# A change to a kernel

A Trainium2 kernel in raw Bass. Each change is traced through the code before it is run; then its result is given, and at the end why.

## The inputs

From the reference program:

~~~python
D_MODEL = 1024
BATCH = 1
SEQ = 256
DEPTH = 2
HEAD_DIM = 64
N_HEADS_A = 8
N_HEADS_B = 8
WIDTH_AB = (N_HEADS_A + N_HEADS_B) * HEAD_DIM
IN_AB = 3 * WIDTH_AB + N_HEADS_B
DILATED_CONFIGS = ((128, 1), (512, 4), (2048, 16))
ROPE_THETA = 500000.0
ROPE_DIM = HEAD_DIM // 4
BLOCK = 128
HGRN_EXPAND = 128
N_HEADS_C = D_MODEL // HGRN_EXPAND
HGRN_DK = HGRN_EXPAND
HGRN_DV = D_MODEL // N_HEADS_C
HGRN_CHUNK = 64
D_FF = 2816
N_EXPERTS = 8
TOP_K = 2
D_FF_EXPERT = 3584
N_EVEN = (DEPTH + 1) // 2
N_ODD = DEPTH // 2
EPS = 1e-6
kernel_name = "hybrid_dilated_fox_hgrn2_moe"
_drawn_inputs = setup_inputs
def setup_inputs(seed: int = 0) -> dict:
    key = jax.random.key(seed)
    ks = jax.random.split(key, 20)
    def w(k, shape, fan_in):
        return jax.random.normal(k, shape, jnp.float32) * fan_in ** -0.5
    def gain(k, shape):
        return 1.0 + 0.02 * jax.random.normal(k, shape, jnp.float32)
    x = jax.random.normal(ks[0], (BATCH, SEQ, D_MODEL), jnp.float32)
    offsets = jax.random.randint(ks[1], (BATCH, 1), 0, 4096, dtype=jnp.int32)
    positions = offsets + jnp.arange(SEQ, dtype=jnp.int32)[None, :]
    return {
        "x": x,
        "positions": positions,
        "norm_mix": gain(ks[2], (DEPTH, D_MODEL)),
        "norm_ffn": gain(ks[3], (DEPTH, D_MODEL)),
        "w_in_ab": w(ks[4], (N_EVEN, D_MODEL, IN_AB), D_MODEL),
        "fgate_bias": 3.0 + 0.5 * jax.random.normal(ks[5], (N_EVEN, N_HEADS_B), jnp.float32),
        "w_out_ab": w(ks[6], (N_EVEN, WIDTH_AB, D_MODEL), WIDTH_AB),
        "w_in_c": w(ks[7], (N_ODD, D_MODEL, 4 * D_MODEL), D_MODEL),
        "lower_bounds": 0.1 * jax.random.normal(ks[8], (DEPTH, D_MODEL), jnp.float32),
        "gnorm_c": gain(ks[9], (N_ODD, HGRN_DV)),
        "w_out_c": w(ks[10], (N_ODD, D_MODEL, D_MODEL), D_MODEL),
        "w_gate_ffn": w(ks[11], (N_EVEN, D_MODEL, D_FF), D_MODEL),
        "w_up_ffn": w(ks[12], (N_EVEN, D_MODEL, D_FF), D_MODEL),
        "w_down_ffn": w(ks[13], (N_EVEN, D_FF, D_MODEL), D_FF),
        "router": w(ks[14], (N_ODD, D_MODEL, N_EXPERTS), D_MODEL),
        "w_gate_moe": w(ks[15], (N_ODD, N_EXPERTS, D_MODEL, D_FF_EXPERT), D_MODEL),
        "w_up_moe": w(ks[16], (N_ODD, N_EXPERTS, D_MODEL, D_FF_EXPERT), D_MODEL),
        "w_down_moe": w(ks[17], (N_ODD, N_EXPERTS, D_FF_EXPERT, D_MODEL), D_FF_EXPERT),
        "norm_final": gain(ks[18], (D_MODEL,)),
    }
def setup_inputs(seed=0):
    import zlib
    import numpy as np
    out = dict(_drawn_inputs(seed))
    spreads = {}
    factors = {}
    for name, (base, spread) in spreads.items():
        noise = np.random.default_rng([zlib.crc32(name.encode()), seed]).standard_normal(out[name].shape)
        drawn = base * np.exp(spread * noise) if base else spread * noise
        out[name] = __import__('jax').numpy.asarray(drawn.astype(out[name].dtype))
    for name, factor in factors.items():
        out[name] = (out[name] * factor).astype(out[name].dtype)
    return out
~~~

## The kernel

This version passes the check below. Parts that the changes do not touch are left out, as marked.

~~~python
from contextlib import ExitStack
import numpy as np
import concourse.bass as bass
from concourse import mybir
ALU = mybir.AluOpType
ACT = mybir.ActivationFunctionType
F32 = mybir.dt.float32
F32R = mybir.dt.float32r
I32 = mybir.dt.int32
U32 = mybir.dt.uint32
AX_X = mybir.AxisListType.X
P = 128
SEQ = 256
T = SEQ // P
D = 1024
# ... lines 16 to 30 left out
RAW = 6
SPLIT = 3
CHUNK_F = 2048
WORK = 4
BANKS_E = 6
LEVELS = (64, 32, 16, 8, 4, 2, 1)
# ... lines 37 to 41 left out
    half = ROPE_DIM // 2
# ... lines 43 to 72 left out
class Turns:
    def __init__(self, places, beside=None):
        self.places, self.at = list(places), 0
        self.used, self.where = ({}, {}) if beside is None else (beside.used, beside.where)
    def take(self, key):
        place = self.places[self.at % len(self.places)]
        self.at += 1
# ... lines 80 to 82 left out
def trunk(nc, x, positions, norm_mix, norm_ffn, w_in_ab, fgate_bias, w_out_ab, w_in_c, lower_bounds,
# ... lines 84 to 106 left out
        for half in range(2):
# ... lines 108 to 110 left out
    C_ORDER = (2, 3, 0, 1, 4, 6, 5, 7)
# ... lines 112 to 127 left out
    enqueue_pair("c", C_ORDER[0], w_c)
    enqueue_ff(2, FG - 1)
    for c in C_ORDER[1:]:
        enqueue_pair("c", c, w_c)
    for c in range(2):
        enqueue_pair("oc", c, w_oc)
# ... lines 134 to 137 left out
    assert PER_ITEM % RAW == 0
# ... lines 139 to 142 left out
    side = Turns(range(WORK, WORK + 4), work)
    with ExitStack() as ctx:
        def sb(name, shape, dt=F32):
            return ctx.enter_context(nc.sbuf_tensor(name, shape, dt))
        sems = {}
        def sem(name):
            if name not in sems:
                sems[name] = ctx.enter_context(nc.semaphore(name))
            return sems[name]
# ... lines 152 to 167 left out
        XN = sb("XN", [P, T, D])
        raw = sb("raw", [P, RAW, CHUNK_F])
# ... lines 170 to 172 left out
        with ExitStack() as before:
            def sb1(name, shape, dt=F32):
                return before.enter_context(nc.sbuf_tensor(name, shape, dt))
            A = [sb1(f"A{i}", [P, 2048]) for i in range(5)]
# ... lines 177 to 211 left out
        S = [A[4][:, 384 * i:384 * i + 384] for i in range(SRING)]
        PARKED = [XN[:, 0, 768:1024]]
        PT = [XN[:, 0, 0:384], XN[:, 0, 384:768], XN[:, 1, 0:384]]
# ... lines 215 to 218 left out
        def bank_full(i):
            return sem(f"bank_full{i}")
        def bank_free(i):
            return sem(f"bank_free{i}")
        def evacuated(eng, key):
            b, use = work.where[key]
            eng.wait_ge(bank_free(b), use)
        def product(eng, key):
            b, use = work.where[key]
            eng.wait_ge(bank_full(b), use)
            return psum[b], b
        def product_of(key):
            b, use = work.where[key]
            return bank_full(b), use
        NLV = len(LEVELS) + 1
        def parts_of(key):
            return hi_lo[:, split_slot[key], 0, :], hi_lo[:, split_slot[key], 1, :]
        def split_high(act, key):
            n = position[key]
            act.wait_ge(full(n % RAW), 32 * (n // RAW + 1))
# ... lines 239 to 248 stand in the diff
            item_keys += [("gu", g), ("ht", g - 1)]
            if g == GE // 2:
                item_keys += [("x", 0), ("x", 1), ("selT",), ("gate",)]
        item_keys += [("ht", GE - 1)] + [("y", n) for n in range(4)]
# ... lines 253 to 286 left out
        def passes(eng, items):
            items(0)
            eng.wait_ge(sem("overflow_ready"), 1)
            more = eng.value_load(overflow[0:1, 0:1], min_val=0, max_val=1)
            with eng.If(more > 0):
                items(1)
        def filled(b):
            return bank_full(b), work.used[b]
        done_at = {}
        moe = {}
        BC, KC, QC = (A[i][:, :].rearrange("p (h q) -> p h q", h=NHC) for i in range(3))
        VC = A[3][:, :].rearrange("p (t n) -> p t n", t=T)
        SG = A[4][:, :].rearrange("p (t n) -> p t n", t=T)
        LV = arena[:, 0:2048].rearrange("p (b h q) -> p b h q", b=2, h=4)
        DL = arena[:, 2048:3072].rearrange("p (h q) -> p h q", h=4)
        AT = hbuf[:, :, :].rearrange("p a (h t q) -> p (a h) t q", h=2, t=T)
        AX_ = XN[:, 1, 512:1024].rearrange("p (h q) -> p h q", h=4)
# ... lines 304 to 309 left out
        def _(pe):
            def claim(key, turns=work):
                b, use = turns.take(key)
                if use > 1:
                    pe.wait_ge(bank_free(b), use - 1)
                return psum[b], b
            def transposed(src, name, ready):
                pe.wait_ge(*ready)
                for j in range(KD // 2):
                    ps, b = claim((name, j))
# ... lines 320 to 324 left out
                    last.then_inc(bank_full(b), 1)
                for j in range(KD // 2):
                    evacuated(pe, (name, j))
            def split(key):
                pe.wait_ge(sem("split_lo"), position[key] + 1)
                return parts_of(key)
            halves_used = [0]
            def half_used(last, key):
                halves_used[0] += 1
                last.then_inc(sem("half_used"), 1)
                done_at[key] = (sem("half_used"), halves_used[0])
# ... lines 336 to 340 left out
            def project_T_steps(name, c, out_name, turns=work):
                banks = [claim((out_name, j), turns) for j in range(2)]
                for half in range(2):
                    key = (name, c, half)
                    w = [v.rearrange("p (k n) -> p k n", k=4) for v in split(key)]
                    for j in range(4):
# ... lines 347 to 350 left out
                        if half:
                            if j % 2:
                                last.then_inc(bank_full(banks[j // 2][1]), 1)
                            if j == 3:
                                done_at[key] = filled(banks[1][1])
                        elif j == 3:
# ... lines 357 to 365 left out
            def project_steps(name, c, out_name, turns=work):
                banks = [claim((out_name, t), turns) for t in range(T)]
                for half in range(2):
                    key = (name, c, half)
                    for t, last in enumerate(token_product(key, half, [b[0][:, :] for b in banks], 0, 0)):
                        if half:
                            last.then_inc(bank_full(banks[t][1]), 1)
                            if t == T - 1:
                                done_at[key] = filled(banks[t][1])
                        elif t == T - 1:
# ... lines 376 to 383 left out
            def out_project(name, frees, sums):
                if frees:
                    pe.wait_ge(sem("acc_free"), frees)
                for c in range(2):
# ... lines 388 to 394 left out
                    done_at[key] = (sem("acc_full"), sums + 2 * c + 2)
            pe.wait_ge(sem("consts_in"), 16)
            pe.wait_ge(sem("vecs_in"), 16 * 3)
            ps, b = claim("vecs")
            nc.tensor.transpose(ps[:, 0:6 * KD], vec_rows[:, :], consts[0:6 * KD, C_ID:C_ID + 6 * KD])\
                .then_inc(bank_full(b), 1)
            transposed(XN, "mix0", (sem("xn_ready"), 2))
            def narrow_product(key, use):
                pe.wait_ge(sem("narrow_low"), use)
                ps, b = claim(key)
# ... lines 405 to 410 left out
                last.then_inc(bank_full(b), 1)
# ... lines 412 to 415 left out
            for n, name in enumerate(("qa", "ka")):
                for jj in range(2):
                    evacuated(pe, (name, jj))
                    ps, b = claim(("rot", name, jj))
                    nc.tensor.matmul(ps[:, :], perm, RAW_ROT[name][:, 2 * jj:2 * jj + 2, :],
                                     start=True, stop=True).then_inc(bank_full(b), 1)
            def scores(h):
# ... lines 423 to 427 left out
                if h == NHA:
                    for n in ("qb", "kb"):
                        for jj in range(2):
                            evacuated(pe, (n, jj))
                    pe.wait_ge(sem("fox_ready"), 1)
                ps, b = claim(("s", h), side)
# ... lines 434 to 440 left out
                last.then_inc(bank_full(b), 1)
            def probs_T(h):
                pe.wait_ge(sem("probs_ready"), h + 1)
                ps, b = claim(("p", h), side)
# ... lines 445 to 447 left out
                last.then_inc(bank_full(b), 1)
            def values(h):
                evacuated(pe, ("p", h))
                if h % NHA == 0:
                    for t in range(T):
                        evacuated(pe, ("va" if h < NHA else "vb", t))
                pair = h // 2
                if h % 2 == 0:
                    claim(("o", pair), outputs)
# ... lines 457 to 462 left out
                last.then_inc(bank_full(b) if h % 2 else sem("even_values"), 1)
# ... lines 464 to 481 left out
            for pair in range(NH // 2):
                evacuated(pe, ("o", pair))
            out_project("oab", 0, 0)
            transposed(XN, "ffn0", (sem("xn_ready"), 4))
            pe.wait_ge(sem("acc_free"), 4)
            for g in range(FG + 1):
                if g < FG:
                    banks = [claim(("gu", g, t)) for t in range(T)]
# ... lines 490 to 492 left out
                if g > 0:
                    for t in range(T):
                        evacuated(pe, ("gu", g - 1, t))
                    ps, b = claim(("ht", g - 1))
# ... lines 497 to 500 left out
                    last.then_inc(bank_full(b), 1)
                if g < FG:
                    for t, last in enumerate(token_product(("ff", g, 1), 1, [b[0][:, :] for b in banks], 0, 0)):
                        last.then_inc(bank_full(banks[t][1]), 1)
                    done_at[("ff", g, 1)] = filled(banks[1][1])
                if g > 0:
                    i = g - 1
                    w = [v.rearrange("p (f n) -> p f n", f=2) for v in split(("ff", i, 2))]
                    evacuated(pe, ("ht", i))
# ... lines 510 to 516 left out
                    done_at[("ff", i, 2)] = (sem("down_used"), i + 1)
            transposed(XN, "mix1", (sem("xn_ready"), 6))
            for c, name in ((2, "f0"), (3, "f1"), (0, "q0"), (1, "q1")):
                project_T("c", c, name)
            def c_pieces():
# ... lines 522 to 527 stand in the diff
                        for jj in range(2):
                            evacuated(pe, (f"q{half}", jj))
                        pe.wait_ge(sem("kc_ready"), 1)
                    else:
                        pe.wait_ge(sem("level_ready"), half * NLV + n)
                    kk, qq = level_operands(half, n)
                    for g in range(1 if n == 1 else 2):
                        ps, b = claim(("lv", half, n, g), side)
# ... lines 536 to 538 left out
                            else:
                                hh, t = 2 * g + i // 2, i % 2
                                lhs, rhs = kk[:, hh, P * t:P * t + P], qq[:, hh, P * t:P * t + P]
                            last = nc.tensor.matmul(ps[:, P * i:P * i + P], lhs, rhs, start=True, stop=True)
# ... lines 543 to 565 stand in the diff
            transposed(XN, "ffn1", (sem("xn_ready"), 8))
            narrow_product("router_T", 2)
            evacuated(pe, "router_T")
            ps, b = claim("router")
            for t in range(T):
                last = nc.tensor.transpose(ps[:, NE * t:NE * t + NE], logits[:, P * t:P * t + P], consts[0:NE, C_ID:C_ID + NE])
            last.then_inc(bank_full(b), 1)
            pe.wait_ge(sem("chosen_ready"), 1)
            ps, b = claim("rank")
# ... lines 575 to 580 left out
            nc.tensor.matmul(ps[:, 2 * NE:3 * NE], ones, chosen[1], start=False, stop=True).then_inc(bank_full(b), 1)
            def gather(nxt, banks):
                for h in range(2):
                    ps = banks(("x", h))
                    for k in range(4):
                        for t in range(T):
                            kk = P * (4 * h + k)
                            last = nc.tensor.matmul(ps[:, P * k:P * k + P], XN[:, t, kk:kk + P], sel[:, t, :],
# ... lines 589 to 601 left out
            for key, last in gather(0, lambda key: claim(("first",) + key)[0]):
                last.then_inc(bank_full(work.where[("first",) + key][0]), 1)
            for key in (("x", 0), ("x", 1), ("selT",), ("gate",)):
                evacuated(pe, ("first",) + key)
            pe.wait_ge(sem("acc_free"), 12)
            def item(i, par, last_item):
# ... lines 608 to 612 left out
                def ready(kind, g):
                    pe.wait_ge(sem("split_lo"), split_ready(i, kind, g, last_item))
# ... lines 615 to 664 left out
        def _(sp):
            sp.dma_start(X[:, :, :], x[0].rearrange("(t p) n -> p t n", p=P)).then_inc(sem("x_in"), 16)
            def load(n, parts):
                for off, blocks, width, stride, src in parts:
                    dst = raw[:, n % RAW, :].rearrange("p (k n) -> p k n", n=stride)
                    k0, c0 = divmod(off, stride)
                    sp.dma_start(dst[:, k0:k0 + blocks, c0:c0 + width], src).then_inc(full(n % RAW), 16)
            for n, (key, parts) in enumerate(stream):
                if n >= RAW:
                    sp.wait_ge(sem("split_lo"), n - RAW + 1)
# ... lines 675 to 679 left out
            def items(p):
                for kind, g, n in PASS_START:
                    sp.wait_ge(sem("split_lo"), p * NE * PER_ITEM + N0 + n - RAW + 1)
                    load(N0 + n, expert_parts(kind, 0, g))
                def item(i, e, last):
                    for g in range(GE):
                        for kind, gg, n in item_splits(i, g, last):
                            sp.wait_ge(sem("split_lo"), n + (N0 - RAW + 1))
# ... lines 688 to 696 left out
            for t in range(T):
                sp.wait_ge(sem("out_ready"), t + 1)
                sp.dma_start(out[0, P * t:P * t + P, :], XN[:, t, :]).then_inc(sem("out_done"), 16)
            sp.wait_ge(sem("out_done"), 16 * T)
        @block.gpsimd
        def _(pool):
            for b in range(BANKS_E):
                pool.sem_inc(sem(f"expert_free{b}"), 1)
            nc.gpsimd.memset(A[0][:, :], 0.0).then_inc(sem("queries_cleared"), 1)
            nc.gpsimd.memset(gate_rows[:, :].bitcast(F32), 0.0).then_inc(sem("gates_cleared"), 1)
            nc.gpsimd.memset(hT[:, :, :, :].bitcast(F32), 0.0).then_inc(sem("gates_cleared"), 1)
# ... lines 708 to 719 stand in the diff
            act.dma_start(vec_rows[0:2 * KD, :], norm_mix.rearrange("l (k p) -> (l k) p", p=P)).then_inc(sem("vecs_in"), 16)
            act.dma_start(vec_rows[2 * KD:4 * KD, :], norm_ffn.rearrange("l (k p) -> (l k) p", p=P)).then_inc(sem("vecs_in"), 16)
            act.dma_start(vec_rows[4 * KD:6 * KD, :], lower_bounds.rearrange("l (k p) -> (l k) p", p=P)).then_inc(sem("vecs_in"), 16)
            act.dma_start(wf, w_ab[:, 3072:3072 + NHB].rearrange("(k p) n -> p k n", p=P)).then_inc(sem("wf_in"), 16)
# ... lines 724 to 729 left out
            def norm(n, x_ready):
                act.wait_ge(*x_ready)
                for t in range(T):
                    nc.scalar.activation(XN[:, t, :], X[:, t, :], ACT.Square,
# ... lines 734 to 737 left out
                nc.scalar.activation(XN[:, 1, :], X[:, 1, :], ACT.Copy, scale=small[:, RS + 1:RS + 2])\
                    .then_inc(sem("xn_ready"), 1)
            def evacuate_T(name, g):
                for j in range(KD // 2):
                    ps, b = product(act, (name, j))
                    if g is None:
                        nc.scalar.activation(HTH[:, 2 * j:2 * j + 2, :], ps[:, :].rearrange("p (u q) -> p u q", u=2),
                                             ACT.Copy).then_inc(sem("xt_high"), 1)
                    else:
                        for kk in range(2):
                            k = 2 * j + kk
                            last = nc.scalar.activation(HTH[:, k, :], ps[:, 256 * kk:256 * kk + 256], ACT.Copy,
                                                        scale=vec_cols[:, g + k:g + k + 1])
# ... lines 751 to 754 left out
            def narrow_high(raw_, arrived):
                act.wait_ge(arrived, 16)
                nc.scalar.activation(narrow[:, 0, :, :], raw_, ACT.Copy).then_inc(sem("narrow_high"), 1)
            narrow_high(wf, sem("wf_in"))
            high("ab", 0, 0)
            evacuated(act, "vecs")
# ... lines 761 to 765 left out
            for row in (0, 32):
                nc.scalar.activation(gate_cols[row:row + NHB], onehot, ACT.Copy).then_inc(sem("onehot_placed"), 1)
            def copy_T(name, dst, scale, func=ACT.Copy):
                for j in range(2):
                    ps, b = product(act, (name, j))
                    nc.scalar.activation(dst[:, 2 * j:2 * j + 2, :], ps[:, :].rearrange("p (u q) -> p u q", u=2), func,
                                         scale=scale).then_inc(bank_free(b), 1)
# ... lines 773 to 781 left out
            nc.scalar.activation(fox[:, 3, :], fox[:, 3, :], ACT.Exp, scale=-1.0).then_inc(sem("fox_exp"), 1)
# ... lines 783 to 788 left out
            for j in range(2):
                ps, b = product(act, ("qb", j))
                both = ps[:, :].rearrange("p (u q) -> p u q", u=2)
                nc.scalar.activation(Q["b"][0:HD, 2 * j:2 * j + 2, 0, :], both[0:HD], ACT.Copy, scale=HD ** -0.5)
                nc.scalar.activation(Q["b"][HD:P, 2 * j:2 * j + 2, 1, :], both[HD:P], ACT.Copy, scale=HD ** -0.5)\
                    .then_inc(bank_free(b), 1)
# ... lines 795 to 801 left out
            def head_pair_out(pair):
                ps, b = product(act, ("o", pair))
                if pair < len(PARKED):
                    nc.scalar.activation(PARKED[pair], ps[:, 0:SEQ], ACT.Copy).then_inc(bank_free(b), 1)
                    return
                if pair == len(PARKED):
                    act.wait_ge(*done_at[("ab", 5, 1)])
                    for early in range(pair):
                        evacuated(act, ("o", early))
                        nc.scalar.activation(HTH[:, early, :], PARKED[early], ACT.Copy).then_inc(sem("out_high"), 1)
                nc.scalar.activation(HTH[:, pair, :], ps[:, 0:SEQ], ACT.Copy).then_inc(sem("out_high"), 1)
            for i in range(NH + 5):
# ... lines 814 to 823 left out
                if 2 <= i < NH + 2:
# ... lines 825 to 830 left out
                    ps, b = product(act, ("p", h))
                    nc.scalar.activation(PT[h % 3], ps[:, 0:3 * P], ACT.Copy).then_inc(bank_free(b), 1)
# ... lines 833 to 841 left out
            for g in range(FG + 1):
                if g > 0:
                    ps, b = product(act, ("ht", g - 1))
                    nc.scalar.activation(hT[:, (g - 1) % 2, 0, :], ps[:, :], ACT.Copy).then_inc(sem("hT_high"), 1)
                if g < FG - 1:
                    high("ff", g + 1, 0)
                elif g == FG - 1:
                    high("c", C_ORDER[0], 0)
                if g < FG:
                    for t in range(T):
                        ps, b = product(act, ("gu", g, t))
# ... lines 853 to 856 left out
                    else:
                        high("c", C_ORDER[0], 1)
                    high("ff", g, 2)
            high("c", C_ORDER[1], 0)
# ... lines 861 to 864 left out
            high("c", C_ORDER[1], 1)
            copy_T("f0", BC[:, 0:4, :], 1.0, ACT.Sigmoid)
            high("c", C_ORDER[2], 0)
            high("c", C_ORDER[2], 1)
            copy_T("f1", BC[:, 4:8, :], 1.0, ACT.Sigmoid)
            high("c", C_ORDER[3], 0)
            high("c", C_ORDER[3], 1)
            copy_T("q0", QC[:, 0:4, :], P ** -0.5)
            high("c", C_ORDER[4], 0)
            act.wait_ge(sem("f_ready"), 1)
            nc.scalar.activation(BC[:, :, :], BC[:, :, :], ACT.Ln).then_inc(sem("logf_ready"), 1)
            high("c", C_ORDER[4], 1)
            copy_T("q1", QC[:, 4:8, :], P ** -0.5)
            high("c", C_ORDER[5], 0)
            def gates(c):
                for t in range(T):
                    ps, b = product(act, (f"g{c}", t))
                    nc.scalar.activation(SG[:, t, 512 * c:512 * c + 512], ps[:, :], ACT.Silu).then_inc(bank_free(b), 1)
            def beside_level(step):
                chunk = {2: (C_ORDER[5], 1), 4: (C_ORDER[6], 0), 6: (C_ORDER[6], 1), 8: (C_ORDER[7], 0), 10: (C_ORDER[7], 1)}
                if step in chunk:
                    high("c", *chunk[step])
                if step in (12, 14, 16):
# ... lines 888 to 893 stand in the diff
                nc.scalar.activation(head_ms, head_ms, ACT.Sqrt).then_inc(sem("head_rms"), 1)
            for half in range(2):
                for n in range(1, NLV + 1):
                    act.wait_ge(sem("delta_ready"), half * NLV + n)
                    if n >= 3:
                        act.wait_ge(*done_at[("level", half, n - 2)])
                    elif half == 1:
                        act.wait_ge(*done_at[("level", 0, NLV - (1 if (NLV - n) % 2 else 0))])
                    for r in range(2):
                        width = P if n == 1 else LEVELS[n - 2]
                        dst, src = (v.rearrange("p h (m side z) -> p (h m) side z", side=2, z=width)[:, :, r, :]
# ... lines 905 to 916 stand in the diff
            def high_e(kind, g, slot, value, arrived, free_wait):
                act.wait_ge(full(slot), arrived)
                act.wait_ge(*free_wait)
                nc.scalar.activation(e_split(kind, g)[0], raw[:, slot, :], ACT.Copy).then_inc(sem("split_hi"), 1)
            def raw_place(n0, i):
                n = N0 + n0
                return n % RAW, i * (32 * PER_ITEM // RAW) + 32 * (n // RAW + 1)
            def pass_start(p, which):
                for kind, g, n in which:
                    slot, arrived = raw_place(n, NE * p)
                    if p == 0 and g == 0:
                        wait = done_at[("oc", (kind + 1) // 2, (kind + 1) % 2)]
                    elif p == 0:
                        wait = (sem("acc_full"), 8)
                    elif kind == 0:
                        wait = (sem("expert_half_used"), GE * NE * p + g - 1)
                    elif kind == 1:
# ... lines 934 to 943 left out
            def place_x(par, wait):
                for h in range(2):
                    ps = wait(("x", h))
                    nc.scalar.activation(XE[:, par, 0, 4 * h:4 * h + 4, :], ps[:, :].rearrange("p (k q) -> p k q", k=4),
                                         ACT.Copy).then_inc(sem("xe_high"), 1)
                ps = wait(("selT",))
                return nc.scalar.activation(selT[:, par, :], ps[:, 0:T * P], ACT.Copy)
            b = work.where[("first", "selT")][0]
            place_x(0, lambda key: product(act, ("first",) + key)[0]).then_inc(bank_free(b), 1)
            pass_start(0, PASS_START[2:])
            def item(i, par, last):
# ... lines 955 to 957 left out
                def split_step(g, which):
                    for (kind, gg, n), (_, _, n0) in zip(item_splits(i, g, last), item_splits(0, g, last)):
# ... lines 960 to 964 left out
                        elif kind == 1:
                            wait = e_full(("gu", gg - 2), i)
                        elif gg >= 2:
# ... lines 968 to 971 left out
                for g in range(GE + 1):
                    if g > 0:
                        nc_ = there(("ht", g - 1))
                        nc.scalar.activation(hT[:, (g - 1) % 2, 0, 0:256], nc_[:, 0:256], ACT.Copy)\
# ... lines 976 to 984 left out
                for c in range(2):
                    nc.scalar.activation(ye[:, 512 * c:512 * c + 512], ybank[c][:, :], ACT.Copy,
                                         scale=slot_gate[:, par:par + 1]).then_inc(sem("ye_ready"), 1)
# ... lines 988 to 999 left out
        def _(dve):
            count = [0]
            def link(ins):
                count[0] += 1
                ins.then_inc(sem("dve_chain"), 1)
                dve.wait_ge(sem("dve_chain"), count[0])
            def norm(n):
# ... lines 1007 to 1012 left out
                nc.vector.tensor_scalar(XN[:, 0, :], X[:, 0, :], small[:, RS:RS + 1], None, ALU.mult)\
                    .then_inc(sem("xn_ready"), 1)
            highs = [0]
            def evacuate_T(name, g):
                for j in range(KD // 2):
# ... lines 1018 to 1024 left out
                    else:
                        for kk in range(2):
                            k = 2 * j + kk
                            last = nc.vector.scalar_tensor_tensor(HTL[:, k, :], ps[:, 256 * kk:256 * kk + 256],
                                                                  vec_cols[:, g + k:g + k + 1], HTH[:, k, :].bitcast(F32),
# ... lines 1030 to 1036 stand in the diff
                    dve.wait_ge(wait[0], wait[1] + (n + 1 if already is None else 0))
                    xs = X[:, t, 512 * c:512 * c + 512]
                    nc.vector.tensor_tensor(xs, xs, acc[2 * t + c][:, :], ALU.add).then_inc(sem("acc_free"), 1)
            ps, b = product(dve, "vecs")
            nc.vector.tensor_copy(vec_cols[:, :], ps[:, 0:6 * KD]).then_inc(bank_free(b), 1)
# ... lines 1042 to 1047 left out
            low("ab", 0, 0)
            evacuated(dve, "vecs")
            evacuate_T("mix0", gain["mix0"])
            low("ab", 0, 1)
            low("ab", 1, 0)
# ... lines 1053 to 1073 left out
            ps, b = product(dve, "flogit")
            nc.vector.tensor_scalar(fox[:, 2, :], ps[0:NHB, 0:SEQ], fbias[:, 0:1], None, ALU.add).then_inc(bank_free(b), 1)
            evacuated(dve, "flogit")
# ... lines 1077 to 1080 left out
            def rotate(name, n):
                for jj in range(2):
                    ps, b = product(dve, ("rot", name, jj))
# ... lines 1084 to 1088 left out
                    nc.vector.tensor_tensor(rt, ps[:, :].rearrange("p (u q) -> p u q", u=2),
                                            sinT.unsqueeze(1).to_broadcast([P, 2, SEQ]), ALU.mult).then_inc(bank_free(b), 1)
                    evacuated(dve, ("rot", name, jj))
# ... lines 1092 to 1101 left out
            def copy_tokens(name, dst, c0):
                for t in range(T):
                    ps, b = product(dve, (name, t))
                    nc.vector.tensor_copy(dst[:, t, c0:c0 + 512], ps[:, :]).then_inc(bank_free(b), 1)
            low("ab", 1, 1)
            low("ab", 2, 0)
            low("ab", 2, 1)
            low("ab", 3, 0)
# ... lines 1110 to 1112 left out
            low("ab", 3, 1)
            low("ab", 4, 0)
# ... lines 1115 to 1127 left out
            low("ab", 4, 1)
            def beside_head(i):
                if i in (0, 2):
                    low("ab", 5, i // 2)
                if i in (5, 6, 7):
                    low("oab", *((0, 0), (0, 1), (1, 0))[i - 5])
                if i == 6:
                    copy_tokens("vb", V, 512)
            for i in range(NH + 5):
                if i < NH:
                    h = i
                    if h >= SRING:
                        dve.wait_ge(bank_full(work.where[("p", h - SRING)][0]), work.where[("p", h - SRING)][1])
                    ps, b = product(dve, ("s", h))
                    m = score_mask["a" if h < NHA else "b"]
                    for t in range(T):
                        at = slice(P * t, P * t + P * (t + 1))
                        last = nc.vector.tensor_tensor_reduce(
                            out=S[h % SRING][:, at], in0=ps[:, at], in1=m[:, at], scale=1.0, scalar=-3.0e38,
                            op0=ALU.add, op1=ALU.max, accum_out=small[:, MX + 2 * h + t:MX + 2 * h + t + 1])
                    last.then_inc(bank_free(b), 1)
                    evacuated(dve, ("s", h))
# ... lines 1150 to 1159 left out
                if i >= 5 + 2 * len(PARKED) and i % 2 == 1:
# ... lines 1161 to 1166 left out
                    nc.vector.tensor_tensor(HTL[:, pair, :], psum[b][:, 0:SEQ], HTH[:, pair, :].bitcast(F32),
                                            ALU.subtract).then_inc(bank_free(b), 1)
                beside_head(i)
            low("oab", 1, 1)
            low("ff", 0, 0)
# ... lines 1172 to 1175 left out
            low("ff", 0, 1)
            norm(1)
            evacuate_T("ffn0", gain["ffn0"])
            for g in range(FG + 1):
                if g > 0:
                    b, _ = work.where[("ht", g - 1)]
                    dve.wait_ge(sem("hT_high"), g)
                    nc.vector.tensor_tensor(hT[:, (g - 1) % 2, 1, :], psum[b][:, :],
                                            hT[:, (g - 1) % 2, 0, :].bitcast(F32), ALU.subtract).then_inc(bank_free(b), 1)
                if g < FG - 1:
                    low("ff", g + 1, 0)
                elif g == FG - 1:
                    low("c", C_ORDER[0], 0)
                if g < FG:
                    for t in range(T):
# ... lines 1191 to 1193 left out
                        nc.vector.tensor_tensor(ht_, ht_, psum[b][:, 256:512], ALU.mult).then_inc(bank_free(b), 1)
                    if g < FG - 1:
                        low("ff", g + 1, 1)
                    else:
                        low("c", C_ORDER[0], 1)
                    low("ff", g, 2)
            residual((sem("down_used"), FG), 0)
            low("c", C_ORDER[1], 0)
# ... lines 1202 to 1213 left out
            low("c", C_ORDER[1], 1)
            low("c", C_ORDER[2], 0)
            low("c", C_ORDER[2], 1)
            low("c", C_ORDER[3], 0)
            for c in range(2):
                for jj in range(2):
                    evacuated(dve, (f"f{c}", jj))
# ... lines 1221 to 1226 left out
            low("c", C_ORDER[3], 1)
            low("c", C_ORDER[4], 0)
            low("c", C_ORDER[4], 1)
            low("c", C_ORDER[5], 0)
# ... lines 1231 to 1235 left out
            def delta(half, n):
                bh = BC[:, 4 * half:4 * half + 4, :]
                if n == 1:
                    ends = [bh[:, :, CHUNK * c + CHUNK - 1:CHUNK * c + CHUNK] for c in range(4)]
                    wide = [P, 4, CHUNK]
                    d = [DL[:, :, CHUNK * c:CHUNK * c + CHUNK] for c in range(4)]
                    s4 = [bh[:, :, CHUNK * c:CHUNK * c + CHUNK] for c in range(4)]
                    nc.vector.tensor_tensor(d[1], s4[1], ends[1].to_broadcast(wide), ALU.subtract)
                    link(nc.vector.tensor_tensor(d[0], s4[0], ends[0].to_broadcast(wide), ALU.subtract))
                    nc.vector.tensor_tensor(d[0], d[0], ends[1].to_broadcast(wide), ALU.subtract)
                    nc.vector.tensor_copy(d[2], s4[2])
                    last = nc.vector.tensor_tensor(d[3], s4[3], ends[2].to_broadcast(wide), ALU.add)
                elif LEVELS[n - 2] == CHUNK:
                    v, dv = (u.rearrange("p h (m side z) -> p (h m) side z", side=2, z=CHUNK) for u in (bh, DL))
                    nc.vector.tensor_tensor(dv[:, :, 0, :], v[:, :, 0, :],
                                            v[:, :, 0, CHUNK - 1:CHUNK].to_broadcast([P, 8, CHUNK]), ALU.subtract)
                    last = nc.vector.tensor_copy(dv[:, :, 1, :], v[:, :, 1, :])
                else:
                    width = LEVELS[n - 2]
                    v, dv = (u.rearrange("p h (m z) -> p (h m) z", z=2 * width) for u in (bh, DL))
                    last = nc.vector.tensor_tensor(dv, v, v[:, :, width - 1:width].to_broadcast([P, 4 * SEQ // (2 * width), 2 * width]),
                                                   ALU.subtract)
                last.then_inc(sem("delta_ready"), 1)
            def scale_operands(half, n):
                width = P if n == 1 else LEVELS[n - 2]
                for r, src in enumerate((KC, QC)):
                    dst, sv = (v.rearrange("p h (m side z) -> p (h m) side z", side=2, z=width)[:, :, r, :]
                               for v in (LV[:, n % 2], src[:, 4 * half:4 * half + 4, :]))
# ... lines 1264 to 1274 stand in the diff
                if n == 1:
                    ps, b = product(dve, ("lv", half, 1, 0))
                    nc.vector.tensor_copy(AX_, ps[:, :].rearrange("p (h q) -> p h q", h=4)).then_inc(bank_free(b), 1)
                    return
                for g in range(2):
                    ps, b = product(dve, ("lv", half, n, g))
                    dst = AT[:, 2 * g:2 * g + 2].rearrange("p h t q -> p (h t) q")
                    pv = ps[:, :].rearrange("p (h q) -> p h q", h=4)
                    if n == 0:
                        last = nc.vector.tensor_tensor(dst, pv, consts[:, C_ID:C_ID + P].unsqueeze(1)
                                                       .to_broadcast([P, 4, P]), ALU.mult)
                    else:
                        last = nc.vector.copy_predicated(dst, level_mask[:, n - 2, :].unsqueeze(1)
                                                         .to_broadcast([P, 4, P]), pv)
                    last.then_inc(bank_free(b), 1)
                evacuated(dve, ("lv", half, n, 1))
            def head_of(half, t, i):
                return XN[:, t, 512 * half + P * i:512 * half + P * i + P]
            def head_squares(half):
                for t in range(T):
                    evacuated(dve, ("hgrn_o", half, t))
# ... lines 1296 to 1304 stand in the diff
                dve.wait_ge(sem("head_rms"), half + 1)
                hm = small[:, MX + 8 * half:MX + 8 * half + 8]
                link(nc.vector.reciprocal(hm, hm))
                dve.wait_ge(sem("gate_ready"), 2 * half + 2)
                for t in range(T):
                    for i in range(4):
                        last = nc.vector.scalar_tensor_tensor(
                            head_of(half, t, i), head_of(half, t, i),
                            small[:, MX + 8 * half + 4 * t + i:MX + 8 * half + 4 * t + i + 1],
                            SG[:, t, 512 * half + P * i:512 * half + P * i + P], ALU.mult, ALU.mult)
                last.then_inc(sem("hgrn_ready"), 1)
            dve.wait_ge(sem("level_masks"), 1)
# ... lines 1317 to 1338 stand in the diff
            low("oc", 1, 1)
            residual((sem("acc_full"), 4), None)
            def low_e(kind, g, slot, value):
                dve.wait_ge(sem("split_hi"), value)
                high_, low_ = e_split(kind, g)
                nc.vector.tensor_tensor(low_, raw[:, slot, :], high_.bitcast(F32), ALU.subtract).then_inc(sem("split_lo"), 1)
            def pass_start(p, which):
                for kind, g, n in which:
                    low_e(kind, g, (N0 + n) % RAW, p * NE * PER_ITEM + N0 + n + 1)
# ... lines 1348 to 1353 left out
            nc.vector.tensor_tensor(XN[:, :, :], XN[:, :, :], gain_row[:, :].unsqueeze(1).to_broadcast([P, T, D]),
                                    ALU.mult).then_inc(sem("xg_ready"), 1)
            pass_start(0, PASS_START[1:2])
            ps, b = product(dve, "router_T")
            nc.vector.tensor_copy(logits, ps[0:NE, 0:SEQ]).then_inc(bank_free(b), 1)
            ps, b = product(dve, "router")
            nc.vector.tensor_copy(route[:, :, 0:NE], ps[:, 0:2 * NE].rearrange("p (t e) -> p t e", t=T)).then_inc(bank_free(b), 1)
            evacuated(dve, "router")
# ... lines 1362 to 1387 left out
            ps, b = product(dve, "rank")
            rank = rank_of[:, :, 0:NE]
            link(nc.vector.tensor_scalar(rank, ps[:, 0:2 * NE].rearrange("p (t e) -> p t e", t=T), 1.0, None, ALU.add))
            nc.vector.reduce_max(small[:, 120:121], ps[:, 2 * NE:3 * NE], AX_X).then_inc(bank_free(b), 1)
            evacuated(dve, "rank")
# ... lines 1393 to 1411 left out
            place_x(0, 0, lambda key: product(dve, ("first",) + key),
                    lambda key: psum[work.where[("first",) + key][0]],
                    lambda key: bank_free(work.where[("first",) + key][0]))
            pass_start(0, PASS_START[2:])
            def item(i, par, last):
                def bank(key):
                    return ebank[item_at[key] % BANKS_E]
                def split_step(g, which):
                    for (kind, gg, n), (_, _, n0) in zip(item_splits(i, g, last), item_splits(0, g, last)):
                        if kind in which:
                            low_e(kind, gg, (N0 + n0) % RAW, n + (N0 + 1))
# ... lines 1423 to 1459 left out
            for t in range(T):
                nc.vector.tensor_tensor(XN[:, t, :], XN[:, t, :], gain_row[:, :], ALU.mult).then_inc(sem("out_ready"), 1)
# ... lines 1462 to 1480 left out
~~~

## The check

Each version is built for the chip and then run in the instruction-level simulator with its race detector on. The run must end, and the outputs must be finite and agree with the reference within bounds. A version can fail by a data race, a semaphore race, a deadlock, NaN or inf, wrong values, a read of memory that it has not written, or a refusal by the build. The simulator fills memory that was never written with NaN and refuses most reads of bytes that still belong to an earlier tile.

## Change 1, to the kernel above

~~~diff
--- before.py
+++ after.py
@@ -239,10 +239,12 @@
             if before_in_slot[key] is not None:
                 act.wait_ge(*done_at[before_in_slot[key]])
             nc.scalar.activation(parts_of(key)[0], raw[:, n % RAW, :], ACT.Copy).then_inc(sem("split_hi"), 1)
-        def split_low(dve, key):
+        def split_low(eng, key, tensor_tensor, handed_over=False):
             n = position[key]
-            dve.wait_ge(sem("split_hi"), n + 1)
-            nc.vector.tensor_tensor(parts_of(key)[1], raw[:, n % RAW, :], parts_of(key)[0].bitcast(F32),
+            if handed_over:
+                eng.wait_ge(sem("split_lo"), n)
+            eng.wait_ge(sem("split_hi"), n + 1)
+            tensor_tensor(parts_of(key)[1], raw[:, n % RAW, :], parts_of(key)[0].bitcast(F32),
                                     ALU.subtract).then_inc(sem("split_lo"), 1)
         item_keys = [("gu", 0)]
         for g in range(1, GE):
@@ -522,6 +524,24 @@
                 for c, name in ((4, "v0"), (6, "g0"), (5, "v1"), (7, "g1")):
                     yield from project_steps("c", c, name, beside)
             pieces = c_pieces()
+            def hgrn_outputs(half):
+                evacuated(pe, ("lv", half, 1, 0))
+                for g in range(2):
+                    evacuated(pe, ("lv", half, NLV, g))
+                for t in range(T):
+                    evacuated(pe, (f"v{half}", t))
+                for t in range(T):
+                    ps, b = claim(("hgrn_o", half, t), side)
+                    for i in range(4):
+                        o = ps[:, P * i:P * i + P]
+                        h = 4 * half + i
+                        if t == 0:
+                            last = nc.tensor.matmul(o, AT[:, i, 0, :], VC[:, 0, P * h:P * h + P], start=True, stop=True)
+                        else:
+                            nc.tensor.matmul(o, AX_[:, i, :], VC[:, 0, P * h:P * h + P], start=True, stop=False)
+                            last = nc.tensor.matmul(o, AT[:, i, 1, :], VC[:, 1, P * h:P * h + P], start=False, stop=True)
+                    last.then_inc(bank_full(b), 1)
+                done_at[("at", half)] = filled(b)
             for half in range(2):
                 for n in range(len(LEVELS) + 2):
                     if n == 0:
@@ -543,23 +563,10 @@
                         last.then_inc(bank_full(b), 1)
                     done_at[("level", half, n)] = filled(b)
                     next(pieces, None)
-                evacuated(pe, ("lv", half, 1, 0))
-                for g in range(2):
-                    evacuated(pe, ("lv", half, NLV, g))
-                for t in range(T):
-                    evacuated(pe, (f"v{half}", t))
-                for t in range(T):
-                    ps, b = claim(("hgrn_o", half, t), side)
-                    for i in range(4):
-                        o = ps[:, P * i:P * i + P]
-                        h = 4 * half + i
-                        if t == 0:
-                            last = nc.tensor.matmul(o, AT[:, i, 0, :], VC[:, 0, P * h:P * h + P], start=True, stop=True)
-                        else:
-                            nc.tensor.matmul(o, AX_[:, i, :], VC[:, 0, P * h:P * h + P], start=True, stop=False)
-                            last = nc.tensor.matmul(o, AT[:, i, 1, :], VC[:, 1, P * h:P * h + P], start=False, stop=True)
-                    last.then_inc(bank_full(b), 1)
-                done_at[("at", half)] = filled(b)
+                    if half == 1 and n == 0:
+                        hgrn_outputs(0)
+                if half == 1:
+                    hgrn_outputs(1)
             assert next(pieces, "done") == "done"
             transposed(XN, "hgrn_out", (sem("hgrn_ready"), 2))
             out_project("oc", 8, 4)
@@ -708,12 +715,18 @@
             pool.wait_ge(sem("onehot_placed"), 2)
             nc.gpsimd.memset(A[1][:, :], 0.0).then_inc(sem("queries_cleared"), 1)
             pool.wait_ge(sem("gnorm_in"), 16)
-            for c in range(2):
+            def gated(c):
                 for t in range(T):
                     evacuated(pool, (f"g{c}", t))
                     sgv = SG[:, t, 512 * c:512 * c + 512].rearrange("p (h n) -> p h n", h=4)
                     nc.gpsimd.tensor_tensor(sgv, sgv, gnorm[:, :].unsqueeze(1).to_broadcast([P, 4, P]),
                                             ALU.mult).then_inc(sem("gate_ready"), 1)
+            for key in (("c", C_ORDER[5], 1), ("c", C_ORDER[6], 0), ("c", C_ORDER[6], 1), ("c", C_ORDER[7], 0)):
+                split_low(pool, key, nc.gpsimd.tensor_tensor, key == ("c", C_ORDER[5], 1))
+            gated(0)
+            for key in (("c", C_ORDER[7], 1), ("oc", 0, 0), ("oc", 0, 1), ("oc", 1, 0)):
+                split_low(pool, key, nc.gpsimd.tensor_tensor)
+            gated(1)
         @block.scalar
         def _(act):
             act.dma_start(consts[:, :], c_float).then_inc(sem("consts_in"), 16)
@@ -888,6 +901,10 @@
                     high("oc", *((0, 0), (0, 1), (1, 0))[(step - 12) // 2])
                 if step in (8, 16):
                     gates(step // 16)
+            def copy_heads(half):
+                for t in range(T):
+                    ps, b = product(act, ("hgrn_o", half, t))
+                    nc.scalar.activation(XN[:, t, 512 * half:512 * half + 512], ps[:, :], ACT.Copy).then_inc(bank_free(b), 1)
             def head_roots(half):
                 head_ms = small[:, MX + 8 * half:MX + 8 * half + 8]
                 act.wait_ge(sem("head_ms"), half + 1)
@@ -905,12 +922,13 @@
                                     for v in (LV[:, n % 2], DL))
                         last = nc.scalar.activation(dst, src, ACT.Exp, scale=(-1.0, 1.0)[r])
                     last.then_inc(sem("decay_ready"), 1)
+                    if half == n == 1:
+                        beside_level(NLV + 1)
+                        copy_heads(0)
                     beside_level(half * (NLV + 1) + n)
                 if half == 1:
                     head_roots(0)
-                for t in range(T):
-                    ps, b = product(act, ("hgrn_o", half, t))
-                    nc.scalar.activation(XN[:, t, 512 * half:512 * half + 512], ps[:, :], ACT.Copy).then_inc(bank_free(b), 1)
+                    copy_heads(1)
             head_roots(1)
             evacuate_T("hgrn_out", None)
             high("oc", 1, 1)
@@ -1030,7 +1048,7 @@
                                                                   ALU.mult, ALU.subtract)
                     last.then_inc(bank_free(b), 1)
             def low(*key):
-                split_low(dve, key)
+                split_low(dve, key, nc.vector.tensor_tensor, key == ("oc", 1, 1))
             def residual(wait, already):
                 for n in range(4):
                     c, t = divmod(n, 2)
@@ -1264,11 +1282,6 @@
                     last = nc.vector.tensor_tensor(dst, dst, sv, ALU.mult)
                 last.then_inc(sem("level_ready"), 1)
             def beside_level(step):
-                chunk = {2: (C_ORDER[5], 1), 4: (C_ORDER[6], 0), 6: (C_ORDER[6], 1), 8: (C_ORDER[7], 0), 10: (C_ORDER[7], 1)}
-                if step in chunk:
-                    low("c", *chunk[step])
-                if step in (12, 14, 16):
-                    low("oc", *((0, 0), (0, 1), (1, 0))[(step - 12) // 2])
                 if step in (4, 12):
                     copy_tokens(f"v{step // 12}", VC, 512 * (step // 12))
             def select(half, n):
@@ -1296,9 +1309,9 @@
                     for i in range(4):
                         o = head_of(half, t, i)
                         last = nc.vector.tensor_tensor_reduce(
-                            out=DL[:, i, P * t:P * t + P], in0=o, in1=o, scale=1.0, scalar=0.0,
+                            out=XN[:, 0, 512 + P * i:640 + P * i] if half == 0 else DL[:, i, P * t:P * t + P], in0=o, in1=o, scale=1.0, scalar=0.0,
                             op0=ALU.mult, op1=ALU.add, accum_out=small[:, MX + 8 * half + 4 * t + i:MX + 8 * half + 4 * t + i + 1])
-                link(last)
+                    link(last)
                 hm = small[:, MX + 8 * half:MX + 8 * half + 8]
                 nc.vector.tensor_scalar(hm, hm, 1.0 / P, EPS, ALU.mult, ALU.add).then_inc(sem("head_ms"), 1)
             def head_scale(half):
@@ -1317,22 +1330,28 @@
             for half in range(2):
                 for jj in range(2):
                     evacuated(dve, (f"q{half}", jj))
-                if half == 1:
-                    beside_level(NLV + 1)
-                    dve.wait_ge(*done_at[("at", 0)])
-                    dve.wait_ge(sem("decay_ready"), NLV)
-                delta(half, 1)
+            delta(0, 1)
+            for half in range(2):
                 for n in range(1, NLV + 1):
                     dve.wait_ge(sem("decay_ready"), half * NLV + n)
                     if n < NLV:
                         delta(half, n + 1)
+                    elif half == 0:
+                        delta(1, 1)
                     scale_operands(half, n)
-                    select(half, n - 1)
+                    if half == 0 and n == NLV:
+                        select(0, n - 1)
+                        select(0, NLV)
+                    elif n > 1 or half == 0:
+                        select(half, n - 1)
+                    else:
+                        dve.wait_ge(*done_at[("at", 0)])
+                        select(1, 0)
                     beside_level(half * (NLV + 1) + n)
-                if half == 1:
-                    head_squares(0)
-                    head_scale(0)
-                select(half, NLV)
+                    if half == 1 and n == 3:
+                        head_squares(0)
+            select(1, NLV)
+            head_scale(0)
             head_squares(1)
             head_scale(1)
             evacuate_T("hgrn_out", None)
~~~

### Trace

1. The hunks, in order.
- Hunk 1: `split_low` takes an engine and an instruction. With `handed_over` it waits `split_lo >= n`.
- Hunks 2 and 3: the `hgrn_o` matmuls (`AT`, `AX_`, `VC`, `side` banks) become `hgrn_outputs`. Half 0 now runs after level (1,0).
- Hunk 4: GpSimd takes eight `split_low` calls (`raw`, `hi_lo`, `split_hi`, `split_lo`), with `gated(0)` and `gated(1)` between and after them.
- Hunks 5 and 6: ScalarE's `copy_heads(0)` moves to step (1,1), with an added `beside_level(9)`.
- Hunk 7: `("oc",1,1)` is handed back to VectorE.
- Hunk 8: VectorE's `beside_level` loses its splits.
- Hunk 9: `head_squares(0)` sends its scratch output to `XN[:, 0, 512:1024]`, and `link` now follows each `t`.
- Hunk 10: VectorE's level loop is reordered.

2. Is `split_lo` incremented in order across engines? Take n0 as the position of `("c",6,1)`.
- GpSimd first waits `split_lo >= n0`, which only VectorE's earlier splits can supply. It then increments n0+1 to n0+8.
- `low("oc",1,1)` has position n0+8, by the order of ScalarE's `high` calls, and waits `split_lo >= n0+8`. One engine increments at a time.
- The operands are SBUF only, which suits GpSimd. The dtype of `hi_lo` is in lines left out.
- Each split writes its own slot's low part after a `split_hi` wait, and ScalarE's `before_in_slot` wait protects the slot.

3. Which chunk does each TensorE piece need? `project_steps` appears to yield per (half, t), but the yield line is left out. There are 18 `next` calls, at steps 0 to 17. Four chunks give 16 yields, which fits `next(pieces, "done")`.
- v0 takes steps 0 to 3, g0 4 to 7, v1 8 to 11 and g1 12 to 15.
- The g0 banks fill at steps 6 and 7.
- `gated(0)` waits for ScalarE's `gates(0)` at step 8.
- GpSimd's split of `("c",7,1)` follows `high` at step 10 and is needed at step 14. `gated(0)` needs nothing later than step 8, so no cycle forms there.

4. Does `beside_level(9)` now run twice? On VectorE the old explicit call is removed. The loop gives steps 1 to 8 and then 10 to 17, since 9·1+1 = 10. Step 9 does nothing on either engine, because the conditions name 2, 4, 6, 8, 10, 12, 14 and 16. Step 12 still copies v1, which `hgrn_outputs(1)` needs.

5. Can the new order deadlock at the boundary between halves?
- VectorE at (0,8) waits `decay_ready >= 8`, then runs `delta(1,1)` (`delta_ready` 9), `scale_operands` (`level_ready` 8), `select(0,7)` and `select(0,8)`.
- TensorE runs level (0,8), then level (1,0), which claims side banks freed by those selects, then `hgrn_outputs(0)`.
- The side ring has 4 banks. Half 0 claims 2+1+14 = 17 times, indices 0 to 16. Level (1,0) takes 17 and 18 (slots 1, 2). `hgrn_o` half 0 takes 19 and 20 (slots 3, 0), last used by (0,8) g0 at index 15 and g1 at index 16, both freed by `select(0,8)`.
- ScalarE at (1,1) waits for `delta_ready` 9 and level (0,7), runs exp, then `copy_heads(0)`.
- VectorE at (1,1) runs `delta(1,2)` and the scaling, waits for `("at",0)`, then runs `select(1,0)`, which frees slots 1 and 2. Level (1,1) takes index 21, slot 1.
- The step-9 piece precedes `hgrn_outputs(0)`. It needs `("c",5,0)`, whose `high` runs at step 6, and a `beside` bank whose ring is left out. No printed wait closes a cycle.

6. Are `DL` and `LV` protected? `delta(1,1)` writes `DL` after `decay_ready >= 8`, so ScalarE has finished reading it. `scale_operands` touches `LV` after the same wait. ScalarE's (1,1) writes `LV[:,1]` after level (0,7), and (1,2) writes `LV[:,0]` after level (0,8), as the unchanged wait gives. Those orderings hold.

7. Is `AT` protected? `select(1,0)` writes `AT` after `done_at[("at",0)]`. `select(1,1)` rewrites `AX_` later in the same queue, behind the same wait. `hgrn_outputs(0)` reads `AT` after evacuation of (0,8) g0 and g1, and reads `AX_` after evacuation of (0,1). Both hazards are covered.

8. Does `copy_heads(0)` clash with other users of `XN`? It writes `XN[:, t, 0:512]`, while `AX_` is `XN[:, 1, 512:1024]`, so the two are disjoint. `copy_heads(1)` at t=1 overwrites `AX_` only after `bank_full` of the t=1 bank, whose matmuls are the readers of `AX_`.

9. The new scratch `XN[:, 0, 512 + P*i : 640 + P*i]` spans columns 512 to 1024 of t=0 for i = 0 to 3.
- It is disjoint from the inputs `head_of(0,t,i)` in columns 0 to 512, and from `AX_` at t=1.
- Both t passes write it, and the moved `link(last)` separates them.
- `DL` is live at (1,3), and half 0 no longer writes it.
- The earlier readers of these bytes are the mix1 transposes, which finished before every level product that VectorE waited on.

10. Is that scratch write ordered before ScalarE's `copy_heads(1)` at t=0, which writes the same bytes?
- `head_squares(0)` at (1,3) is linked. The later `scale_operands(1,4..8)` increment `level_ready`, and `select(1,8)` frees banks that `hgrn_outputs(1)` waits on. ScalarE waits on that function's `bank_full`.
- In addition, `head_roots(0)` waits `head_ms >= 1` just before `copy_heads(1)`, and that increment follows both links. The hazard is closed twice over.

11. Does the end of the loop run through?
- `head_squares(0)` waits for the evacuation of `hgrn_o` half 0, which happened at ScalarE's (1,1).
- ScalarE finishes (1,8), then `head_roots(0)` gives `head_rms` 1.
- VectorE runs `select(1,8)`, then `head_scale(0)`, which needs `gate_ready` 2.
- `head_scale(1)` needs `gate_ready` 4. That requires GpSimd's split of `("oc",1,0)`, after ScalarE's `high` at step 16, then `gated(1)` after `gates(1)` at step 16.
- With SPLIT = 3, that `high` waits on the key three positions back, `("c",7,1)`, done at step 15 if the slots rotate evenly. `split_slot` is left out. Level (1,6) is step 15, so it is reachable.

12. What went with the removed lines?
- The evacuation waits for q0 and q1 now both come first. ScalarE copies q1 before the levels start, so these waits are met.
- The wait on `decay_ready >= 8` survives inside the loop.
- The removed `low` calls carried `split_hi` waits. Their effect on SG and `VC` is nil, since those have their own bank waits.
- Consecutive delta and scale instructions use `DL` and `LV` separately. `select(0,8)` follows the `evacuated` wait that ends `select(0,7)`, which covers the overlapping `AT` writes.

13. Are neighbouring GpSimd instructions safe? The Trainium skill's "GPSIMD Engine Reference" warns that consecutive Pool instructions are not a barrier between cores. A slot rewritten three splits later is guarded by the chain `split_lo`, TensorE, `done_at`, `split_hi`. `gated` touches only SG and `gnorm`, each piece once.

14. Weighing. No printed line yields a race, a cycle or wrong data. The riskiest new access is the scratch write into `XN[:, 0, 512:1024]`, closed by `link(last)` and by `act.wait_ge(sem("head_ms"), half + 1)`. Some risk remains in the left-out dtype of `hi_lo` under GpSimd and in the `beside` ring. The forecast is a pass.

Verdict before the run: it passes the check (chance of passing: 72 in 100).

### Result

The version passed the check.

## Why change 1 passed

A near version failed with a data race:

~~~text
RaceCondition: Single-core race (core 0)
WRITE(XN) without proper synchronization with prior op WRITE(XN) which is DVE instruction #414, but this WRITE is only synchronized with DVE instructions through #411.
Prior Instruction I-14518 : DVE TENSOR_TENSOR_REDUCE wait:S[bank_free7]>=13 out=[dt.float32@XN_set+512:[[2048, 128], [1, 128]], dt.float32@small_set+8:[[128, 128], [1, 1]]] in=[dt.float32@XN_set:[[2048, 128], [1, 128]], dt.float32@XN_set:[[2048, 128], [1, 128]], 0, 1] isa_opcode=174 verify=True op_name=TENSOR_TENSOR_REDUCE rd1_en=True subdim=0 shape=CustomDveShape.TTSS imm2=0.0 row=2 perf_max=0 stateful=False 
[cut]
~~~

From that version to this one:

~~~diff
--- before.py
+++ after.py
@@ -1312,5 +1312,5 @@
                             out=XN[:, 0, 512 + P * i:640 + P * i] if half == 0 else DL[:, i, P * t:P * t + P], in0=o, in1=o, scale=1.0, scalar=0.0,
                             op0=ALU.mult, op1=ALU.add, accum_out=small[:, MX + 8 * half + 4 * t + i:MX + 8 * half + 4 * t + i + 1])
-                link(last)
+                    link(last)
                 hm = small[:, MX + 8 * half:MX + 8 * half + 8]
                 nc.vector.tensor_scalar(hm, hm, 1.0 / P, EPS, ALU.mult, ALU.add).then_inc(sem("head_ms"), 1)
~~~

`head_squares(0)` now runs at step (1,3), while `DL` is live, so its unread product goes to `XN[:, 0, 512 + P * i:640 + P * i]`. That address has no `t` in it, so both passes write columns 512 to 1024. The old `DL[:, i, P * t:P * t + P]` was disjoint per `t`, so one `link(last)` after the loop sufficed.

The rule comes from the near version's message: a VectorE write over an earlier VectorE write must be synchronized with it. The `evacuated` wait before t=1 hears only from ScalarE. Indenting `link(last)` makes VectorE wait on `dve_chain` after each pass.

The message's prior instruction I-14518 writes `XN_set+512`, reads `XN_set` and waits `bank_free7>=13`, which makes it the reduce for t=0, i=0. The second write is cut off. The changed line adds only a wait between the two passes, and the one write of the second pass over those bytes is the reduce for t=1, i=0.

The Trainium skill's "VectorE: DVE Perf Modes" measures stale same-engine read-after-write and does not cover write-after-write. Nothing printed reads the scratch values. The chip's behaviour is not run.

The trace in hindsight. Step 9 decided it: both `t` passes write the scratch, and the moved `link(last)` separates them.

Step 5 is false in "`("c",5,0)`, whose `high` runs at step 6": `C_ORDER[6]` is 5, so `("c",5,0)` goes at step 4 and `("c",5,1)` at step 6. Its conclusion stands. Its ring count agrees with the message: index 19 is slot 3, bank 7.

Step 3 guessed the left-out yield placement, and step 11 the left-out `split_slot`. Steps 2, 5 and 14 left the `hi_lo` dtype and the `beside` ring open. The pass settles those for the build and the simulator only.

To carry over. When a throwaway output moves to a new scratch address, check whether the address still depends on every loop index. If two trips now write the same bytes from VectorE in raw Bass, look for a semaphore wait between them.
